# A change to a kernel

A Trainium2 kernel in Tile for eight cores. Each change is traced through the code before it is run; then its result is given, and at the end why.

## The inputs

From the reference program:

~~~python
D_MODEL = 1024
BATCH = 1
SEQ = 256
DEPTH = 2
EPS = 1e-6
POOL_WINDOWS = (2, 4, 8, 16)
N_POOL_GROUPS = len(POOL_WINDOWS)
POOL_GROUP_DIM = D_MODEL // N_POOL_GROUPS
HEAD_DIM = 64
HEADS_PER_GROUP = D_MODEL // HEAD_DIM
DILATED_PATTERNS = ((128, 1), (512, 4), (2048, 16))
N_ATT_GROUPS = len(DILATED_PATTERNS)
N_HEADS_TOTAL = N_ATT_GROUPS * HEADS_PER_GROUP
Q_WIDTH = N_HEADS_TOTAL * HEAD_DIM
KV_WIDTH = 2 * Q_WIDTH
MERGED_WIDTH = HEADS_PER_GROUP * HEAD_DIM
QBLK = 128
NEG_INF = -1e30
N_BUCKETS = 32
MAX_EXACT = N_BUCKETS // 2
MAX_DISTANCE = 2048
D_FF_DENSE = ((8 * D_MODEL // 3 + 255) // 256) * 256
N_EXPERTS = 8
TOP_K = 2
D_FF_EXPERT = 7 * D_MODEL // 2
MOE_BLOCK = 256
N_A_LAYERS = DEPTH // 2
N_B_LAYERS = DEPTH - N_A_LAYERS
N_DENSE = (DEPTH + 1) // 2
N_MOE = DEPTH // 2
kernel_name = "yoco_pool_dilated_moe_hybrid"
_drawn_inputs = setup_float32
def setup_float32(seed: int = 0) -> dict:
    key = jax.random.key(0)
    ks = jax.random.split(key, 20)
    def nrm(k, shape, fan_in):
        return jax.random.normal(k, shape, jnp.float32) * (fan_in ** -0.5)
    def gain(k, shape):
        return 1.0 + 0.05 * jax.random.normal(k, shape, jnp.float32)
    return {
        "x": jax.random.normal(ks[0], (BATCH, SEQ, D_MODEL), jnp.float32),
        "a_norm": gain(ks[1], (N_A_LAYERS, D_MODEL)),
        "a_proj": nrm(ks[2], (N_A_LAYERS, N_POOL_GROUPS, POOL_GROUP_DIM, POOL_GROUP_DIM), POOL_GROUP_DIM),
        "a_scale": gain(ks[3], (N_A_LAYERS, D_MODEL)),
        "kv_norm": gain(ks[4], (D_MODEL,)),
        "w_kv": nrm(ks[5], (D_MODEL, KV_WIDTH), D_MODEL),
        "b_norm": gain(ks[6], (N_B_LAYERS, D_MODEL)),
        "w_q": nrm(ks[7], (N_B_LAYERS, D_MODEL, Q_WIDTH), D_MODEL),
        "w_o": nrm(ks[8], (N_B_LAYERS, MERGED_WIDTH, D_MODEL), MERGED_WIDTH),
        "rel_bias": 0.5 * jax.random.normal(ks[9], (N_BUCKETS, N_HEADS_TOTAL), jnp.float32),
        "ffn_norm": gain(ks[10], (DEPTH, D_MODEL)),
        "dense_w_gate": nrm(ks[11], (N_DENSE, D_MODEL, D_FF_DENSE), D_MODEL),
        "dense_w_up": nrm(ks[12], (N_DENSE, D_MODEL, D_FF_DENSE), D_MODEL),
        "dense_w_down": nrm(ks[13], (N_DENSE, D_FF_DENSE, D_MODEL), D_FF_DENSE),
        "moe_router": nrm(ks[14], (N_MOE, D_MODEL, N_EXPERTS), D_MODEL),
        "moe_w_gate": nrm(ks[15], (N_MOE, N_EXPERTS, D_MODEL, D_FF_EXPERT), D_MODEL),
        "moe_w_up": nrm(ks[16], (N_MOE, N_EXPERTS, D_MODEL, D_FF_EXPERT), D_MODEL),
        "moe_w_down": nrm(ks[17], (N_MOE, N_EXPERTS, D_FF_EXPERT, D_MODEL), D_FF_EXPERT),
        "final_norm": gain(ks[18], (D_MODEL,)),
    }
def setup_float32(seed=0):
    import zlib
    import numpy as np
    out = dict(_drawn_inputs(seed))
    spreads = {}
    factors = {'b_norm': 3.869}
    for name, (base, spread) in spreads.items():
        noise = np.random.default_rng([zlib.crc32(name.encode()), seed]).standard_normal(out[name].shape)
        drawn = base * np.exp(spread * noise) if base else spread * noise
        out[name] = __import__('jax').numpy.asarray(drawn.astype(out[name].dtype))
    for name, factor in factors.items():
        out[name] = (out[name] * factor).astype(out[name].dtype)
    return out
def setup_inputs():
    return {k: jnp.asarray(v).astype(jnp.bfloat16) for k, v in setup_float32(0).items()}
~~~

## The kernel

This version passes the check below. Parts that the changes do not touch are left out, as marked.

~~~python
import math
import numpy as np
import concourse.bass as bass
import concourse.tile as tile
from concourse import mybir
F32 = mybir.dt.float32
BF16 = mybir.dt.bfloat16
F16 = mybir.dt.float16
ACT = mybir.ActivationFunctionType
ALU = mybir.AluOpType
AX = mybir.AxisListType
NCORES = 8
D = 1024
S = 256
EPS = 1e-6
WINDOWS = (2, 4, 8, 16)
NEG = -1e30
FD = 352
FTS = ((0, 128), (128, 128), (256, 96))
FE = 3584
NF = 28
GROUPS = [list(range(8))]
ALL8 = ("core_a", "core_b", "hbm")
def input_shard_spec():
    return {
        "w_o": (None, ALL8, None),
        "dense_w_gate": (None, None, ALL8),
        "dense_w_up": (None, None, ALL8),
        "dense_w_down": (None, ALL8, None),
        "moe_w_gate": (None, ALL8, None, None),
        "moe_w_up": (None, ALL8, None, None),
        "moe_w_down": (None, ALL8, None, None),
    }
def _bf16(a):
    import ml_dtypes
    return np.ascontiguousarray(a).astype(ml_dtypes.bfloat16)
def _bucket(n):
    nf = np.maximum(n, 1).astype(np.float32)
    large = 16 + (np.log(nf / np.float32(16)) / np.float32(math.log(2048 / 16)) * np.float32(16)).astype(np.int32)
    large = np.minimum(large, 31)
    return np.where(n < 16, n, large)
C_ID, C_J, C_UT, C_SEL = 0, 128, 256, 384
NCST = 448
BAND_W = 272
def _constants():
    p = np.arange(128)
    cst = np.zeros((128, NCST), np.float32)
# ... lines 48 to 72 left out
def kernel(tc, ins, outs):
    nc = tc.nc
    V, A, PE, G, SP = nc.vector, nc.scalar, nc.tensor, nc.gpsimd, nc.sync
    out = outs[0]
    pid = nc.partition_id()
# ... lines 78 to 81 left out
    tev_d = nc.dram_tensor("tev_scratch", [2, 3, 384], BF16)
    CAP = 84
    EXTRA = (256 - CAP) // 2
    SYNC = mybir.DependencyInfo(mybir.DependencyClass.Sync, mybir.DependencyReason.DATA)
    import contextlib
    with contextlib.ExitStack() as es:
        wpool = es.enter_context(tc.sbuf_pool(name="wpool", bufs=1))
        pers = es.enter_context(tc.sbuf_pool(name="pers", bufs=1))
        psum = es.enter_context(tc.psum_pool(name="ps", bufs=6))
        psr = es.enter_context(tc.psum_pool(name="psr", bufs=1))
        def bank(dt=F32):
            if dt is F32:
                return psum.tile([128, 512], F32, tag="b", name="b")
            return psum.tile([128, 1024], F16, tag="b", name="bh")
        mg = [wpool.tile([128, 8, 512], BF16, name=f"mg{i}") for i in range(7)]
        mu = [wpool.tile([128, 8, 512], BF16, name=f"mu{i}") for i in range(6)]
        early = wpool.tile([128, 4096], BF16, name="early", tag="mu6")
        cst = pers.tile([128, NCST], F16, name="cst")
        ident = cst[:, C_ID:C_ID + 128]
        gbc = pers.tile([32, 1024], BF16, name="gbc", tag="gbc")
        nhalf = pers.tile([128, 8], F32, name="nhalf")
        gains = pers.tile([128, 5, 8], F32, name="gains")
        resid = [psr.tile([32, 512], F32, name=f"resid{h}") for h in range(2)]
        rt32 = pers.tile([128, 8, 8], F32, name="rt32")
        V.memset(nhalf[:], -0.5)
        invw = pers.tile([128, 8], F32, name="invw")
        for g in range(4):
            V.memset(invw[:, 2 * g:2 * g + 2], 1.0 / WINDOWS[g])
        zz = pers.tile([128, 512], BF16, name="zz")
        V.memset(zz[:], 0.0)
        ones = pers.tile([128, 128], F16, name="ones")
        V.memset(ones[:], 1.0)
        iota = pers.tile([128, 256], F16, name="iota")
        heavy = []
        def weight_dma(out, in_, depth=4):
            ins_ = SP.dma_start(out=out, in_=in_)
            if len(heavy) >= depth:
                tc.add_manual_dep(ins_.ins, heavy[-depth].ins.name, SYNC, reason="bounded backlog")
            heavy.append(ins_)
        def rstd(ss, n, name, pool):
            ms = pool.tile([ss.shape[0], n], F32, name=name + "_ms")
            V.scalar_tensor_tensor(ms[:], ss[:, :, 0], EPS, ss[:, :, 1], ALU.add, ALU.add)
            r = pool.tile([ss.shape[0], n], F32, name=name + "_r")
            G.tensor_tensor(r[:], ms[:], nhalf[0:ss.shape[0], 0:n], ALU.pow)
            return r
        def exchange_partials(part, recv):
            with tc.collective(replica_groups=GROUPS, shared_outs=[recv[:]], sems=1) as cc:
                inc = cc.remote_dma_broadcast_einops(
                    recv[:], part[:], remote_sem=cc.sems[0], rearrange="R (S p) t f -> S (R p) t f")
                cc.wait_inc(cc.sems[0], inc, acquire=[recv[:]])
        def gather_rows(src, dst):
            with tc.collective(replica_groups=GROUPS, shared_outs=[dst[:]], sems=1) as cc:
                inc = cc.remote_dma_broadcast_einops(
                    dst[:], src[:], remote_sem=cc.sems[0], repeat="R (t p) f -> S (R p) t f",
                    sizes={"t": 2, "p": 16})
                cc.wait_inc(cc.sems[0], inc, acquire=[dst[:]])
        def add_received(recv):
            for hf in range(2):
                for t in range(2):
                    mm = PE.matmul(resid[hf][:], lhsT=cst[:, C_SEL + 32 * t:C_SEL + 32 * t + 32],
                                   rhs=recv[:, t, hf * 512:(hf + 1) * 512], start=False, stop=(t == 1),
                                   skip_group_check=True)
            return mm
        def square_sums(ss, pool):
            sq = pool.tile([32, 2, 512], BF16, name="rsq", tag="y")
            for hf in range(2):
                A.activation(sq[:, hf, :], resid[hf][:], ACT.Square, scale=1.0 / 32, accum_out=ss[:, 0, hf:hf + 1])
        def keep_warm(n, after=None):
            with (tc.issue_after(after.ins) if after is not None else contextlib.nullcontext()):
                wb = bank()
                for _ in range(n):
                    PE.matmul(wb[:], lhsT=zz[:, 0:128], rhs=zz[:], start=True, stop=True)
        def buf_e(name):
            return pers.tile([128, 2, 1024], F16, name=name, tag="E4")
        def buf_f(name, dt=F16):
            return pers.tile([128, 2, 1024], dt, name=name, tag="F4")
        with tc.sbuf_pool(name="front", bufs=1) as fr:
            wq = fr.tile([128, 8, 3, 128], BF16, name="wq")
            wk = fr.tile([128, 8, 3, 128], BF16, name="wk")
            wv = fr.tile([128, 8, 3, 128], BF16, name="wv")
            sa_cm = tc.sbuf_pool(name="sa", bufs=1)
            sa = sa_cm.__enter__()
            warm = sa.tile([128, 1], F32, name="warm")
            A.activation(warm[:], nhalf[:, 0:1], ACT.Square)
            x = sa.tile([128, 2, 1024], BF16, name="x")
            for t in range(2):
                SP.dma_start(out=x[:, t, :], in_=ins["x"][0, t * 128:(t + 1) * 128, :])
            grow = sa.tile([40, 128], BF16, name="grow")
# ... lines 170 to 172 left out
            band = sa.tile([128, 4, BAND_W], F16, name="band")
            SP.dma_start(out=cst[:], in_=cst_d[:, :])
            SP.dma_start(out=band[:], in_=band_d[:, :, :])
            proj = sa.tile([128, 8, 256], BF16, name="proj", tag="C4")
            SP.dma_start(out=proj[:], in_=ins["a_proj"][0].rearrange("g (c p) d -> p (g c) d", p=128))
            sbc = early[:, 2304:3328]
            srow = sa.tile([1, 1024], BF16, name="srow")
# ... lines 180 to 182 left out
            relx = sa.tile([33, 3, 2], BF16, name="relx")
            V.memset(relx[32:33, :, :], NEG)
            dg = sa.tile([128, 8, FD], BF16, name="dg")
            du = sa.tile([128, 8, FD], BF16, name="du")
# ... lines 187 to 189 left out
            dd = sa.tile([128, 3, 1024], BF16, name="dd")
            SP.dma_start(out=dd[:, 0:2, :], in_=ins["dense_w_down"][0, 0:256, :].rearrange("(k p) f -> p k f", p=128))
            SP.dma_start(out=dd[0:96, 2, :], in_=ins["dense_w_down"][0, 256:352, :])
            xm = fr.tile([32, 1024], BF16, name="xm")
# ... lines 194 to 197 left out
            rtb = fr.tile([128, 8, 8], BF16, name="rtb")
# ... lines 199 to 208 left out
            wo = fr.tile([128, 1024], BF16, name="wo")
            weight_dma(wo[:], ins["w_o"][0])
            SP.dma_start(out=gbc[:], in_=ins["ffn_norm"][1:2, :].partition_broadcast(32))
            def load_gate_up(i, qs=range(4)):
                for q in qs:
                    for wt, nm in ((mg, "moe_w_gate"), (mu, "moe_w_up")):
                        weight_dma(wt[i][:, 2 * q:2 * q + 2, :],
                                   ins[nm][0, 0, q * 256:(q + 1) * 256, i * 512:(i + 1) * 512].rearrange("(k p) f -> p k f", p=128))
            keep_warm(11)
            ssx = sa.tile([128, 2, 2], F32, name="ssx")
            V.memset(ssx[:], 0.0)
            sqx = sa.tile([128, 2, 1024], F16, name="sqx", tag="A4")
            xn = fr.tile([128, 2, 1024], F16, name="xn", tag="D4")
# ... lines 222 to 236 left out
            gw = sa.tile([128, 8], F32, name="gw")
# ... lines 238 to 243 left out
            projs = fr.tile([128, 8, 256], F16, name="projs")
            gq = fr.tile([128, 8], F32, name="gq")
# ... lines 246 to 250 left out
            pooledT = fr.tile([128, 8, 256], F16, name="pooledT")
# ... lines 252 to 263 left out
            hg = sa.tile([128, 8, 256], F16, name="hg", tag="C4")
            sqh = sa.tile([128, 8, 256], BF16, name="sqh", tag="A4")
# ... lines 266 to 279 left out
            hdn = sa.tile([128, 3, 256], F16, name="hdn")
            rh = sa.tile([128, 256], F32, name="rh")
            gu = {}
            def gate_up(i, parts=(0, 1)):
                f0, fw = FTS[i]
                gu.setdefault(i, {})
                for j in parts:
                    w = (dg, du)[j]
                    ps_ = gu[i][j] = bank()
                    for k in range(8):
                        PE.matmul(ps_[0:fw, 0:256], lhsT=w[:, k, f0:f0 + fw], rhs=hg[:, k, :],
                                  start=(k == 0), stop=(k == 7))
            def act_mul(i):
                f0, fw = FTS[i]
                gp_, up_ = gu[i][0], gu[i][1]
                gs = sa.tile([128, 256], F32, name=f"gs{i}", tag="gs", bufs=2)
                V.tensor_tensor(gs[0:fw, :], gp_[0:fw, 0:256], rh[0:fw, :], ALU.mult)
                A.activation(gs[0:fw, :], gs[0:fw, :], ACT.Silu)
                V.tensor_tensor(hdn[0:fw, i, :], up_[0:fw, 0:256], gs[0:fw, :], ALU.mult)
            warm1 = sa.tile([128, 1], F32, name="warm1")
# ... lines 300 to 305 left out
            mh = sa.tile([128, 2], F32, name="mh")
            V.tensor_scalar(mh[:], ssp[:, 0:2], 1.0 / D, EPS, ALU.mult, ALU.add)
            rcol = sa.tile([128, 2], F32, name="rcol")
            G.tensor_tensor(rcol[:], mh[:], nhalf[:, 0:2], ALU.pow)
            diag = sa.tile([128, 2, 128], F16, name="diag")
# ... lines 311 to 323 left out
            part = fr.tile([128, 2, 1024], F16, name="part", tag="D4")
# ... lines 325 to 337 left out
            inc = cc1.remote_dma_broadcast_einops(recv[:], part[:], remote_sem=cc1.sems[0], rearrange="R (S p) t f -> S (R p) t f")
            cc1.wait_inc(cc1.sems[0], inc, acquire=[recv[:]])
            pm = fr.tile([128, 8, 2, 16], F16, name="pm")
            pview = pooledT[:].rearrange("p c (t s) -> p c t s", t=2)
# ... lines 342 to 364 left out
            bfl = fr.tile([128, 2, 3, 256], BF16, name="bfl")
# ... lines 366 to 368 left out
            mu.append(wpool.tile([128, 8, 512], BF16, name="mu6", tag="mu6"))
# ... lines 370 to 375 left out
            sa_cm.__exit__(None, None, None)
            sc_cm = tc.sbuf_pool(name="sc", bufs=1, reuse_waits="tile")
            sc = sc_cm.__enter__()
            added = add_received(recv)
            h2 = sc.tile([32, 1024], F16, name="h2")
            A.copy(h2[:, 0:512], resid[0][:])
            h2c = V.tensor_copy(h2[:, 512:1024], resid[1][:])
            inc = cc1.remote_dma_broadcast_einops(hx[:], h2[:], remote_sem=cc1.sems[1], repeat="R (t p) f -> S (R p) t f",
                                                  sizes={"t": 2, "p": 16})
            cc1.wait_inc(cc1.sems[1], inc, acquire=[hx[:]])
            cc1_cm.__exit__(None, None, None)
            with tc.issue_after(h2c.ins):
# ... lines 388 to 391 left out
            hnT = sc.tile([128, 8, 256], F16, name="hnT")
# ... lines 393 to 401 left out
            ss2 = sc.tile([128, 2, 2], F32, name="ss2")
            V.memset(ss2[:], 0.0)
            sq2 = sc.tile([128, 2, 1024], BF16, name="sq2")
# ... lines 405 to 407 left out
            diag2 = sc.tile([128, 2, 128], F16, name="diag2")
            for t in range(2):
                V.tensor_scalar(diag2[:, t, :], ident, r2[:, t:t + 1], None, ALU.mult)
            qT = sc.tile([128, 3, 256], F16, name="qT")
            kT = sc.tile([128, 3, 256], F16, name="kT")
            vt = sc.tile([128, 2, 384], F16, name="vt")
            rh2 = sc.tile([128, 256], F32, name="rh2")
            def bias_mm(dst, t, hh, g0, g1):
                w = (t + 1) * 128
                PE.matmul(dst[:, 0:(g1 - g0) * w], lhsT=cst[:, C_J:C_J + 128], rhs=bfl[:, hh, g0:g1, 256 - w:256],
                          start=True, stop=False, skip_group_check=True)
            def qk_mm(dst, o, t, hh, g):
                hs = slice(64 * hh, 64 * hh + 64)
                w = (t + 1) * 128
                PE.matmul(dst[:, o:o + w], lhsT=qT[hs, g, t * 128:(t + 1) * 128], rhs=kT[hs, g, 0:w], start=False, stop=True,
                          skip_group_check=True)
# ... lines 424 to 468 left out
            def softmax_front(t, hh):
                tiles = [lgA[hh][:, 0:512], lgB[hh][:, 0:256]] if t == 1 else [lg0[hh][:, 0:384]]
                nm2 = sc.tile([128, 2], F32, name=f"nm{t}{hh}")
# ... lines 472 to 474 left out
                if t == 1:
                    nm1 = sc.tile([128, 1], F32, name=f"nmx{t}{hh}")
                    last = V.tensor_tensor(nm1[:], nm2[:, 0:1], nm2[:, 1:2], ALU.min)
                    nmx = nm1[:]
                P = sc.tile([128, 768], F16, name=f"P{t}{hh}")
                psm = sc.tile([128, 2], F32, name=f"psm{t}{hh}")
# ... lines 481 to 487 left out
            def vchain(t, hh, prev):
                o = 768 if t == 1 else 384
                P, psm = Ps[t, hh], sums[t, hh]
                with (tc.issue_after(prev.ins) if prev is not None else contextlib.nullcontext()):
                    tot = psm[:, 0:1]
                    if t == 1:
                        pst = sc.tile([128, 1], F32, name=f"pst{t}{hh}")
                        V.tensor_tensor(pst[:], psm[:, 0:1], psm[:, 1:2], ALU.add)
                        tot = pst[:]
                    pri = sc.tile([128, 1], F32, name=f"pri{t}{hh}")
                    V.reciprocal(pri[:], tot)
                    return V.tensor_scalar(P[:, 0:o], P[:, 0:o], pri[:], None, ALU.mult)
            prev = softmax_front(1, 0)
            with tc.issue_after(prev.ins):
                prev = softmax_front(1, 1)
            with tc.issue_after(prev.ins):
                prev = V.tensor_scalar(vt[:, 0, :], vps[0][:, 0:384], r2[:, 0:1], None, ALU.mult)
            prev = vchain(1, 0, prev)
            with tc.issue_after(prev.ins):
                prev = softmax_front(0, 0)
            prev = vchain(1, 1, prev)
            with tc.issue_after(prev.ins):
                prev = V.tensor_scalar(vt[:, 1, :], vps[1][:, 0:384], r2[:, 1:2], None, ALU.mult)
            with tc.issue_after(prev.ins):
                prev = softmax_front(0, 1)
            prev = vchain(0, 0, prev)
            prev = vchain(0, 1, prev)
            oT = sc.tile([128, 256], F16, name="oT")
            ob = {}
            for t, hh in units:
                hs = slice(64 * hh, 64 * hh + 64)
                nk = t + 1
                P = Ps[t, hh]
                ptp = bank(F16)
                for b in range(3 * nk):
                    PE.transpose(ptp[:, b * 128:(b + 1) * 128], P[:, b * 128:(b + 1) * 128], ident)
                PT = sc.tile([128, 768], F16, name=f"PT{t}{hh}", tag="PT", bufs=2)
                (V.tensor_copy if hh == 0 else A.copy)(PT[:, 0:384 * nk], ptp[:, 0:384 * nk])
                if hh == 0:
                    ob[t] = bank()
                op = ob[t]
                for b in range(3 * nk):
                    g, kt = b // nk, b % nk
                    PE.matmul(op[hs, 0:128], lhsT=vt[:, kt, g * 128 + 64 * hh:g * 128 + 64 * hh + 64],
                              rhs=PT[:, b * 128:(b + 1) * 128], start=(b == 0), stop=(b == 3 * nk - 1))
                if hh == 1:
                    A.copy(oT[:, t * 128:(t + 1) * 128], op[:, 0:128])
            part2 = fr.tile([128, 2, 1024], F16, name="part2", tag="D4")
            recv2 = buf_e("recv2")
            for t in (1, 0):
                for hf in range(2):
                    dp = bank()
                    PE.matmul(dp[:], lhsT=oT[:, t * 128:(t + 1) * 128], rhs=wo[:, hf * 512:(hf + 1) * 512], start=True, stop=True)
                    (V.tensor_copy if hf == 0 else A.copy)(part2[:, t, hf * 512:(hf + 1) * 512], dp[:])
            hx3 = buf_f("hx3")
            ge = pers.tile([128, 2, 2], F32, name="ge")
            cc2_cm = tc.collective(replica_groups=GROUPS, shared_outs=[recv2[:], hx3[:], ge[:]], sems=3)
            cc2 = cc2_cm.__enter__()
            inc = cc2.remote_dma_broadcast_einops(recv2[:], part2[:], remote_sem=cc2.sems[0], rearrange="R (S p) t f -> S (R p) t f")
            cc2.wait_inc(cc2.sems[0], inc, acquire=[recv2[:]])
            keep_warm(9)
            add_received(recv2)
            sc_cm.__exit__(None, None, None)
        with tc.sbuf_pool(name="back", bufs=1, reuse_waits="tile") as bk:
            md = [[bk.tile([128, 4, 512], BF16, name=f"md{h}{i}") for i in range(7)] for h in range(2)]
# ... lines 553 to 558 left out
            h3 = bk.tile([32, 1024], F32, name="h3", tag="t4")
            h3g = bk.tile([32, 1024], F16, name="h3g", tag="h3g")
            identf = bk.tile([32, 32], F32, name="identf")
            V.tensor_copy(identf[:], cst[0:32, C_ID:C_ID + 32])
            ss3 = bk.tile([32, 1, 2], F32, name="ss3")
            sq3 = bk.tile([32, 2, 512], BF16, name="sq3", tag="y")
            def sq_act(hf):
                A.activation(sq3[:, hf, :], resid[hf][:], ACT.Square, scale=1.0 / 32, accum_out=ss3[:, 0, hf:hf + 1])
            sq_act(0)
            V.tensor_copy(h3[:, 512:1024], resid[1][:])
            A.copy(h3[:, 0:512], resid[0][:])
            V.tensor_tensor(h3g[:, 0:512], h3[:, 0:512], gbc[:, 0:512], ALU.mult)
            sq_act(1)
            r3 = rstd(ss3, 1, "r3", bk)
            with tc.issue_after(nc.cur_bb.bb.instructions[-2]):
                h3gl = V.tensor_tensor(h3g[:, 512:1024], h3[:, 512:1024], gbc[:, 512:1024], ALU.mult)
            h3p = bank()
            for k in (4, 5, 6, 7, 0, 1, 2, 3):
                PE.transpose(h3p[:, k * 32:(k + 1) * 32], h3[:, k * 128:(k + 1) * 128], identf[:])
            h3T = bk.tile([128, 8, 32], F32, name="h3T", tag="xsT")
            A.copy(h3T[:].rearrange("p a b -> p (a b)"), h3p[:, 0:256])
            lp = bank()
            for k in range(8):
                PE.matmul(lp[0:32, 0:8], lhsT=h3T[:, k, :], rhs=rt32[:, k, :], start=(k == 0), stop=(k == 7))
            gate = bk.tile([32, 8, 2], F32, name="gate")
            top = bk.tile([32, 8], F32, name="top")
            V.max(top[:], lp[0:32, 0:8])
            nv1 = bk.tile([32, 1], F32, name="nv1")
            V.tensor_scalar(nv1[:], top[:, 0:1], r3[:], -1.0, ALU.mult, ALU.mult)
            ee = bk.tile([32, 8], F32, name="ee")
            A.activation(ee[:], lp[0:32, 0:8], ACT.Exp, bias=nv1[:], scale=r3[:])
            V.tensor_scalar(gate[:, :, 1], top[:], 0.0, r3[:], ALU.mult, ALU.add)
            gm = bk.tile([32, 8], F32, name="gm")
            gsum = bk.tile([32, 1], F32, name="gsum")
            V.scalar_tensor_tensor(gm[:], lp[0:32, 0:8], top[:, 1:2], ee[:], ALU.is_ge, ALU.mult, accum_out=gsum[:])
            gri = bk.tile([32, 1], F32, name="gri")
            V.reciprocal(gri[:], gsum[:])
            V.tensor_scalar(gate[:, :, 0], gm[:], gri[:], None, ALU.mult)
            warm2 = bk.tile([32, 1], F32, name="warm2")
            A.activation(warm2[:], ee[:, 0:1], ACT.Silu)
            inc1 = cc2.remote_dma_broadcast_einops(ge[:], gate[:], remote_sem=cc2.sems[2],
                                                   rearrange="R (t p) S c -> S (R p) t c", sizes={"t": 2, "p": 16})
            inc0 = cc2.remote_dma_broadcast_einops(
                hx3[:], h3g[:], remote_sem=cc2.sems[1], repeat="R (t p) f -> S (R p) t f", sizes={"t": 2, "p": 16})
            cc2.wait_inc(cc2.sems[2], inc1, acquire=[ge[:]])
            cc2.wait_inc(cc2.sems[1], inc0, acquire=[hx3[:]])
            cc2_cm.__exit__(None, None, None)
            keep_warm(12)
            mk = bk.tile([128, 2], F16, name="mk")
            V.tensor_scalar(mk[:], ge[:, :, 0], 0.0, None, ALU.is_gt)
            cp = bank()
            PE.matmul(cp[:, 0:2], lhsT=cst[:, C_UT:C_UT + 128], rhs=mk[:], start=True, stop=False, skip_group_check=True)
            PE.matmul(cp[:, 1:2], lhsT=ones[:], rhs=mk[:, 0:1], start=False, stop=True, skip_group_check=True)
            key = bk.tile([128, 2], F32, name="key")
            V.tensor_tensor(key[:], cp[:, 0:2], mk[:], ALU.mult)
            cnt = bank()
            for t in range(2):
                PE.matmul(cnt[0:1, 0:1], lhsT=ones[:, 0:1], rhs=mk[:, t:t + 1], start=(t == 0), stop=(t == 1))
            over = bk.tile([1, 1], F32, name="over")
            V.tensor_scalar(over[:], cnt[0:1, 0:1], float(CAP + EXTRA), None, ALU.is_gt)
            cnt_i = bk.tile([1, 1], mybir.dt.int32, name="cnt_i")
            V.scalar_tensor_tensor(cnt_i[:], cnt[0:1, 0:1], float(CAP), over[:], ALU.is_gt, ALU.add)
            keep_warm(4)
            fbc = pers.tile([32, 1024], BF16, name="fbc", tag="gbc")
            weight_dma(fbc[:], ins["final_norm"][None, :].partition_broadcast(32))
            part3 = bk.tile([128, 2, 1024], F16, name="part3")
            MX = max(CAP, EXTRA)
            Pm = bk.tile([128, 2, MX], F16, name="Pm")
            Pg = bk.tile([128, 2, MX], F16, name="Pg")
            xsT = bk.tile([128, 8, MX], F16, name="xsT", tag="xsT")
            gT = bk.tile([MX, 256], F16, name="gT")
            hm = bk.tile([128, NF, MX], F16, name="hm")
            y = bk.tile([MX, 1024], F16, name="y", tag="y")
            yTs = [bk.tile([128, 4, CAP], F16, name="yT0", tag="t4"), bk.tile([128, 4, CAP], F16, name="yT1")]
            regs = []
            ENGS = (mybir.EngineType.PE, mybir.EngineType.DVE, mybir.EngineType.Activation)
            def gate_up_pass(lo, n):
                slots = iota[:, lo:lo + n]
                for t in range(2):
                    V.tensor_scalar(Pm[:, t, 0:n], slots, key[:, t:t + 1], ge[:, t, 1:2], ALU.is_equal, ALU.mult)
                for q in range(2):
                    xp = bank()
                    for di in range(4):
                        d = 4 * q + di
                        for t in range(2):
                            PE.matmul(xp[:, di * n:(di + 1) * n], lhsT=hx3[:, t, d * 128:(d + 1) * 128], rhs=Pm[:, t, 0:n],
                                      start=(t == 0), stop=(t == 1))
                    (V.tensor_copy if q == 0 else A.copy)(xsT[:, 4 * q:4 * q + 4, 0:n], xp[:, 0:4 * n].rearrange("p (a b) -> p a b", a=4))
                for t in range(2):
                    V.tensor_scalar(Pg[:, t, 0:n], slots, key[:, t:t + 1], ge[:, t, 0:1], ALU.is_equal, ALU.mult)
                for b in range(7):
                    gg, uu = bank(), bank()
                    for ps_, wt in ((gg, mg), (uu, mu)):
                        for fi in range(4):
                            o = fi * n
                            for k in range(8):
                                PE.matmul(ps_[:, o:o + n], lhsT=wt[b][:, k, fi * 128:fi * 128 + 128], rhs=xsT[:, k, 0:n],
                                          start=(k == 0), stop=(k == 7))
                    sg = bk.tile([128, 4 * MX], F16, tag="sg", name=f"sg{lo}{b}", bufs=2)
                    A.activation(sg[:, 0:4 * n], gg[:, 0:4 * n], ACT.Silu)
                    V.tensor_tensor(hm[:, b * 4:(b + 1) * 4, 0:n], sg[:, 0:4 * n].rearrange("p (a b) -> p a b", a=4),
                                    uu[:, 0:4 * n].rearrange("p (a b) -> p a b", a=4), ALU.mult)
                    if b == 1 and lo == 0:
                        regs.append(nc.values_load(cnt_i[0:1, 0:1], engines=tuple(ENGS), min_val=0, max_val=2))
                    if b == 0:
                        gp = bank(F16)
                        for t in range(2):
                            PE.transpose(gp[0:n, t * 128:(t + 1) * 128], Pg[:, t, 0:n], ident)
                        V.tensor_copy(gT[0:n, :], gp[0:n, 0:256])
            def extra_pass(lo, n):
                gate_up_pass(lo, n)
                for hf in range(2):
                    h0 = hf * 512
                    yp = bank()
                    for f in range(NF):
                        PE.matmul(yp[0:n, :], lhsT=hm[:, f, 0:n], rhs=md[hf][f // 4][:, f % 4, :], start=(f == 0), stop=(f == NF - 1))
                    A.copy(y[0:n, h0:h0 + 512], yp[0:n, :])
                    for t in range(2):
                        dp = bank()
                        PE.matmul(dp[:], lhsT=gT[0:n, t * 128:(t + 1) * 128], rhs=y[0:n, h0:h0 + 512], start=True, stop=True)
                        V.tensor_tensor(part3[:, t, h0:h0 + 512], part3[:, t, h0:h0 + 512], dp[:], ALU.add)
            gate_up_pass(0, CAP)
            n = CAP
            FW = 18
            def ws(yp, hf, f0, f1):
                for f in range(f0, f1):
                    for d in range(4):
                        mm = PE.matmul(yp[:, d * n:(d + 1) * n], lhsT=md[hf][f // 4][:, f % 4, d * 128:(d + 1) * 128],
                                       rhs=hm[:, f, 0:n], start=False, stop=(f == f1 - 1), skip_group_check=True)
                return mm
            def zeroed():
                yp = bank()
                PE.matmul(yp[:, 0:4 * n], lhsT=zz[:, 0:128], rhs=zz[:, 0:4 * n], start=True, stop=False, skip_group_check=True)
                return yp
            def scatter(hf):
                h0 = hf * 512
                for t in range(2):
                    dp = bank()
                    PE.matmul(dp[:], lhsT=gT[0:n, t * 128:(t + 1) * 128], rhs=y[0:n, h0:h0 + 512], start=True, stop=True)
                    (V.tensor_copy if t == 0 else A.copy)(part3[:, t, h0:h0 + 512], dp[:])
            yp0 = zeroed()
            ws(yp0, 0, 0, NF)
            tc.switch_hint({e: regs[0] for e in ENGS}, 3, "extra")
            V.tensor_copy(yTs[0][:].rearrange("p a b -> p (a b)"), yp0[:, 0:4 * n])
            ypt = zeroed()
            mm = ws(ypt, 1, 0, 8)
            with tc.issue_after(mm.ins):
                yt = bank(F16)
                for d in range(4):
                    PE.transpose(yt[0:n, d * 128:(d + 1) * 128], yTs[0][:, d, :], ident)
            A.copy(y[0:n, 0:512], yt[0:n, 0:512])
            mm = ws(ypt, 1, 8, FW)
            V.tensor_copy(yTs[1][:].rearrange("p a b -> p (a b)"), ypt[:, 0:4 * n])
            with tc.issue_after(mm.ins):
                scatter(0)
            yp1 = bank()
            for f in range(FW, NF):
                PE.matmul(yp1[0:n, :], lhsT=hm[:, f, 0:n], rhs=md[1][f // 4][:, f % 4, :], start=(f == FW), stop=False, skip_group_check=True)
                if f == NF - 4:
                    for d in range(4):
                        PE.matmul(yp1[0:n, d * 128:(d + 1) * 128], lhsT=yTs[1][:, d, :], rhs=ident, start=False, stop=False, skip_group_check=True)
            A.copy(y[0:n, 512:1024], yp1[0:n, :])
            scatter(1)
            for arm in tc.Switch({e: regs[0] for e in ENGS}, 3, "extra"):
                for j in range(arm):
                    extra_pass(CAP + j * EXTRA, EXTRA)
            recv3 = buf_e("recv3")
            exchange_partials(part3, recv3)
            add_received(recv3)
            ss4 = bk.tile([32, 1, 2], F32, name="ss4")
            square_sums(ss4, bk)
            r4 = rstd(ss4, 1, "r4", bk)
            fo32 = bk.tile([32, 512], F32, name="fo32", tag="t4")
            fo = bk.tile([32, 1024], BF16, name="fo", tag="h3g")
            V.tensor_tensor(fo32[:], resid[1][:], fbc[:, 512:1024], ALU.mult)
            V.scalar_tensor_tensor(fo[:, 0:512], resid[0][:], r4[:], fbc[:, 0:512], ALU.mult, ALU.mult)
            A.activation(fo[:, 512:1024], fo32[:], ACT.Copy, scale=r4[:])
            fin = buf_f("fin", BF16)
            with tc.collective(replica_groups=GROUPS, shared_outs=[fin[:]], sems=2) as cc:
                incs = [cc.remote_dma_broadcast_einops(fin[:, t, :], fo[16 * t:16 * t + 16, :], remote_sem=cc.sems[t],
                                                       repeat="R p f -> S (R p) f") for t in range(2)]
                for t in range(2):
                    cc.wait_inc(cc.sems[t], incs[t], acquire=[fin[:, t, :]])
            for t in range(2):
                SP.dma_start(out=out[0, t * 128:(t + 1) * 128, :], in_=fin[:, t, :])
~~~

## The check

Each version is built for the chip and then run in the instruction-level simulator with its race detector on. The run must end, and the outputs must be finite and agree with the reference within bounds. A version can fail by a data race, a semaphore race, a deadlock, NaN or inf, wrong values, a read of memory that it has not written, or a refusal by the build. The simulator fills memory that was never written with NaN and refuses most reads of bytes that still belong to an earlier tile. Tile gives a tile its slot at its first write; tiles of one tag take their slots in the order in which the code first writes them, while other ready work may be reordered; a deadlock over slots is found when the kernel is built. The race detector takes semaphore waits and drains, with what follows from them, as order. Queue order serves between TensorE's matmuls and transposes, except in the row-tile case below; on another engine it does not order a compute instruction's write after an earlier compute instruction's read, whatever the distance. It also counts as data races, when nothing orders them, two engines on one PSUM bank and 32-partition quadrant, reads included; two matmuls from different row tiles of one tiling mode into one bank and quadrant; and two Pool instructions in which different Q7 cores both read or both write the same 16 partitions, the cores being counted from each operand's start partition. A wait on an engine's compute instruction covers its earlier compute instructions. Most reads of SBUF or PSUM bytes last written under another tensor's name are refused, padding included.

## Change 1, to the kernel above

~~~diff
--- before.py
+++ after.py
@@ -540,7 +540,7 @@
                     PE.matmul(dp[:], lhsT=oT[:, t * 128:(t + 1) * 128], rhs=wo[:, hf * 512:(hf + 1) * 512], start=True, stop=True)
                     (V.tensor_copy if hf == 0 else A.copy)(part2[:, t, hf * 512:(hf + 1) * 512], dp[:])
             hx3 = buf_f("hx3")
-            ge = pers.tile([128, 2, 2], F32, name="ge")
+            ge = pers.tile([128, 2, 9], F32, name="ge")
             cc2_cm = tc.collective(replica_groups=GROUPS, shared_outs=[recv2[:], hx3[:], ge[:]], sems=3)
             cc2 = cc2_cm.__enter__()
             inc = cc2.remote_dma_broadcast_einops(recv2[:], part2[:], remote_sem=cc2.sems[0], rearrange="R (S p) t f -> S (R p) t f")
@@ -580,93 +580,84 @@
             lp = bank()
             for k in range(8):
                 PE.matmul(lp[0:32, 0:8], lhsT=h3T[:, k, :], rhs=rt32[:, k, :], start=(k == 0), stop=(k == 7))
-            gate = bk.tile([32, 8, 2], F32, name="gate")
+            gate = bk.tile([32, 9], F32, name="gate")
             top = bk.tile([32, 8], F32, name="top")
             V.max(top[:], lp[0:32, 0:8])
             nv1 = bk.tile([32, 1], F32, name="nv1")
             V.tensor_scalar(nv1[:], top[:, 0:1], r3[:], -1.0, ALU.mult, ALU.mult)
             ee = bk.tile([32, 8], F32, name="ee")
             A.activation(ee[:], lp[0:32, 0:8], ACT.Exp, bias=nv1[:], scale=r3[:])
-            V.tensor_scalar(gate[:, :, 1], top[:], 0.0, r3[:], ALU.mult, ALU.add)
+            V.tensor_copy(gate[:, 8:9], r3[:])
             gm = bk.tile([32, 8], F32, name="gm")
             gsum = bk.tile([32, 1], F32, name="gsum")
             V.scalar_tensor_tensor(gm[:], lp[0:32, 0:8], top[:, 1:2], ee[:], ALU.is_ge, ALU.mult, accum_out=gsum[:])
             gri = bk.tile([32, 1], F32, name="gri")
             V.reciprocal(gri[:], gsum[:])
-            V.tensor_scalar(gate[:, :, 0], gm[:], gri[:], None, ALU.mult)
+            V.tensor_scalar(gate[:, 0:8], gm[:], gri[:], None, ALU.mult)
             warm2 = bk.tile([32, 1], F32, name="warm2")
             A.activation(warm2[:], ee[:, 0:1], ACT.Silu)
             inc1 = cc2.remote_dma_broadcast_einops(ge[:], gate[:], remote_sem=cc2.sems[2],
-                                                   rearrange="R (t p) S c -> S (R p) t c", sizes={"t": 2, "p": 16})
+                                                   repeat="R (t p) c -> S (R p) t c", sizes={"t": 2, "p": 16})
             inc0 = cc2.remote_dma_broadcast_einops(
                 hx3[:], h3g[:], remote_sem=cc2.sems[1], repeat="R (t p) f -> S (R p) t f", sizes={"t": 2, "p": 16})
             cc2.wait_inc(cc2.sems[2], inc1, acquire=[ge[:]])
             cc2.wait_inc(cc2.sems[1], inc0, acquire=[hx3[:]])
             cc2_cm.__exit__(None, None, None)
-            keep_warm(12)
+            keep_warm(9)
             mk = bk.tile([128, 2], F16, name="mk")
-            V.tensor_scalar(mk[:], ge[:, :, 0], 0.0, None, ALU.is_gt)
+            go = bk.tile([128, 2], F32, name="go")
+            V.tensor_scalar(mk[:].unsqueeze(2), ge[:, :, bass.ds(pid, 1)], 0.0, None, ALU.is_gt)
             cp = bank()
             PE.matmul(cp[:, 0:2], lhsT=cst[:, C_UT:C_UT + 128], rhs=mk[:], start=True, stop=False, skip_group_check=True)
             PE.matmul(cp[:, 1:2], lhsT=ones[:], rhs=mk[:, 0:1], start=False, stop=True, skip_group_check=True)
             key = bk.tile([128, 2], F32, name="key")
             V.tensor_tensor(key[:], cp[:, 0:2], mk[:], ALU.mult)
-            cnt = bank()
-            for t in range(2):
-                PE.matmul(cnt[0:1, 0:1], lhsT=ones[:, 0:1], rhs=mk[:, t:t + 1], start=(t == 0), stop=(t == 1))
-            over = bk.tile([1, 1], F32, name="over")
-            V.tensor_scalar(over[:], cnt[0:1, 0:1], float(CAP + EXTRA), None, ALU.is_gt)
-            cnt_i = bk.tile([1, 1], mybir.dt.int32, name="cnt_i")
-            V.scalar_tensor_tensor(cnt_i[:], cnt[0:1, 0:1], float(CAP), over[:], ALU.is_gt, ALU.add)
             keep_warm(4)
             fbc = pers.tile([32, 1024], BF16, name="fbc", tag="gbc")
             weight_dma(fbc[:], ins["final_norm"][None, :].partition_broadcast(32))
-            part3 = bk.tile([128, 2, 1024], F16, name="part3")
+            part3 = [bk.tile([128, 2, 512], F16, name=f"part3{h}") for h in range(2)]
             MX = max(CAP, EXTRA)
-            Pm = bk.tile([128, 2, MX], F16, name="Pm")
-            Pg = bk.tile([128, 2, MX], F16, name="Pg")
-            xsT = bk.tile([128, 8, MX], F16, name="xsT", tag="xsT")
             gT = bk.tile([MX, 256], F16, name="gT")
             hm = bk.tile([128, NF, MX], F16, name="hm")
             y = bk.tile([MX, 1024], F16, name="y", tag="y")
             yTs = [bk.tile([128, 4, CAP], F16, name="yT0", tag="t4"), bk.tile([128, 4, CAP], F16, name="yT1")]
-            regs = []
-            ENGS = (mybir.EngineType.PE, mybir.EngineType.DVE, mybir.EngineType.Activation)
-            def gate_up_pass(lo, n):
-                slots = iota[:, lo:lo + n]
+            def select(P, lo, n, col):
                 for t in range(2):
-                    V.tensor_scalar(Pm[:, t, 0:n], slots, key[:, t:t + 1], ge[:, t, 1:2], ALU.is_equal, ALU.mult)
+                    V.tensor_scalar(P[:, t, :], iota[:, lo:lo + n], key[:, t:t + 1], (ge[:, t, 8:9] if col else go[:, t:t + 1]), ALU.is_equal, ALU.mult)
+            def gather_slots(Pm, xsT, n):
                 for q in range(2):
                     xp = bank()
                     for di in range(4):
                         d = 4 * q + di
                         for t in range(2):
-                            PE.matmul(xp[:, di * n:(di + 1) * n], lhsT=hx3[:, t, d * 128:(d + 1) * 128], rhs=Pm[:, t, 0:n],
+                            PE.matmul(xp[:, di * n:(di + 1) * n], lhsT=hx3[:, t, d * 128:(d + 1) * 128], rhs=Pm[:, t, :],
                                       start=(t == 0), stop=(t == 1))
-                    (V.tensor_copy if q == 0 else A.copy)(xsT[:, 4 * q:4 * q + 4, 0:n], xp[:, 0:4 * n].rearrange("p (a b) -> p a b", a=4))
-                for t in range(2):
-                    V.tensor_scalar(Pg[:, t, 0:n], slots, key[:, t:t + 1], ge[:, t, 0:1], ALU.is_equal, ALU.mult)
+                    (V.tensor_copy if q == 0 else A.copy)(xsT[:, 4 * q:4 * q + 4, :], xp[:, 0:4 * n].rearrange("p (a b) -> p a b", a=4))
+            def gate_up(xsT, Pg, n, tag):
                 for b in range(7):
                     gg, uu = bank(), bank()
                     for ps_, wt in ((gg, mg), (uu, mu)):
                         for fi in range(4):
                             o = fi * n
                             for k in range(8):
-                                PE.matmul(ps_[:, o:o + n], lhsT=wt[b][:, k, fi * 128:fi * 128 + 128], rhs=xsT[:, k, 0:n],
+                                PE.matmul(ps_[:, o:o + n], lhsT=wt[b][:, k, fi * 128:fi * 128 + 128], rhs=xsT[:, k, :],
                                           start=(k == 0), stop=(k == 7))
-                    sg = bk.tile([128, 4 * MX], F16, tag="sg", name=f"sg{lo}{b}", bufs=2)
+                    sg = bk.tile([128, 4 * MX], F16, tag="sg", name=f"sg{tag}{b}", bufs=2)
                     A.activation(sg[:, 0:4 * n], gg[:, 0:4 * n], ACT.Silu)
                     V.tensor_tensor(hm[:, b * 4:(b + 1) * 4, 0:n], sg[:, 0:4 * n].rearrange("p (a b) -> p a b", a=4),
                                     uu[:, 0:4 * n].rearrange("p (a b) -> p a b", a=4), ALU.mult)
-                    if b == 1 and lo == 0:
-                        regs.append(nc.values_load(cnt_i[0:1, 0:1], engines=tuple(ENGS), min_val=0, max_val=2))
                     if b == 0:
                         gp = bank(F16)
                         for t in range(2):
-                            PE.transpose(gp[0:n, t * 128:(t + 1) * 128], Pg[:, t, 0:n], ident)
+                            PE.transpose(gp[0:n, t * 128:(t + 1) * 128], Pg[:, t, :], ident)
                         V.tensor_copy(gT[0:n, :], gp[0:n, 0:256])
-            def extra_pass(lo, n):
-                gate_up_pass(lo, n)
+            def extra_pass(lo, n, first):
+                ex = pers.tile([128, 12, n], F16, name=f"ex{lo}", tag="E4")
+                xsT, Pm, Pg = ex[:, 0:8, :], ex[:, 8:10, :], ex[:, 10:12, :]
+                select(Pm, lo, n, 1)
+                select(Pg, lo, n, 0)
+                gather_slots(Pm, xsT, n)
+                gate_up(xsT, Pg, n, lo)
                 for hf in range(2):
                     h0 = hf * 512
                     yp = bank()
@@ -676,8 +667,27 @@
                     for t in range(2):
                         dp = bank()
                         PE.matmul(dp[:], lhsT=gT[0:n, t * 128:(t + 1) * 128], rhs=y[0:n, h0:h0 + 512], start=True, stop=True)
-                        V.tensor_tensor(part3[:, t, h0:h0 + 512], part3[:, t, h0:h0 + 512], dp[:], ALU.add)
-            gate_up_pass(0, CAP)
+                        if first:
+                            V.tensor_copy(part3[hf][:, t, :], dp[:])
+                        else:
+                            V.tensor_tensor(part3[hf][:, t, :], part3[hf][:, t, :], dp[:], ALU.add)
+            Pm = bk.tile([128, 2, CAP], F16, name="Pm")
+            Pg = bk.tile([128, 2, CAP], F16, name="Pg")
+            xsT = bk.tile([128, 8, CAP], F16, name="xsT", tag="xsT")
+            select(Pm, 0, CAP, 1)
+            gather_slots(Pm, xsT, CAP)
+            V.tensor_copy(go[:].unsqueeze(2), ge[:, :, bass.ds(pid, 1)])
+            select(Pg, 0, CAP, 0)
+            gate_up(xsT, Pg, CAP, "m")
+            mka = bk.tile([128, 2, 8], F16, name="mka")
+            V.tensor_scalar(mka[:], ge[:, :, 0:8], 0.0, None, ALU.is_gt)
+            cnt = bank()
+            for t in range(2):
+                PE.matmul(cnt[0:1, 0:8], lhsT=ones[:, 0:1], rhs=mka[:, t, :], start=(t == 0), stop=(t == 1))
+            cmax = bk.tile([1, 1], F32, name="cmax")
+            V.tensor_reduce(cmax[:], cnt[0:1, 0:8], AX.X, ALU.max)
+            cnt_i = bk.tile([1, 1], mybir.dt.int32, name="cnt_i")
+            V.tensor_copy(cnt_i[:], cmax[:])
             n = CAP
             FW = 18
             def ws(yp, hf, f0, f1):
@@ -691,14 +701,13 @@
                 PE.matmul(yp[:, 0:4 * n], lhsT=zz[:, 0:128], rhs=zz[:, 0:4 * n], start=True, stop=False, skip_group_check=True)
                 return yp
             def scatter(hf):
-                h0 = hf * 512
                 for t in range(2):
                     dp = bank()
-                    PE.matmul(dp[:], lhsT=gT[0:n, t * 128:(t + 1) * 128], rhs=y[0:n, h0:h0 + 512], start=True, stop=True)
-                    (V.tensor_copy if t == 0 else A.copy)(part3[:, t, h0:h0 + 512], dp[:])
+                    mm = PE.matmul(dp[:], lhsT=gT[0:n, t * 128:(t + 1) * 128], rhs=y[0:n, hf * 512:(hf + 1) * 512], start=True, stop=True)
+                    (V.tensor_copy if t == 0 else A.copy)(part3[hf][:, t, :], dp[:])
+                return mm
             yp0 = zeroed()
             ws(yp0, 0, 0, NF)
-            tc.switch_hint({e: regs[0] for e in ENGS}, 3, "extra")
             V.tensor_copy(yTs[0][:].rearrange("p a b -> p (a b)"), yp0[:, 0:4 * n])
             ypt = zeroed()
             mm = ws(ypt, 1, 0, 8)
@@ -709,8 +718,23 @@
             A.copy(y[0:n, 0:512], yt[0:n, 0:512])
             mm = ws(ypt, 1, 8, FW)
             V.tensor_copy(yTs[1][:].rearrange("p a b -> p (a b)"), ypt[:, 0:4 * n])
+            recv3_t = pers.tile([128, 2, 2, 512], F16, name="recv3", tag="E4")
+            recv3 = [recv3_t[:, h, :, :] for h in range(2)]
+            fin = buf_f("fin", BF16)
+            cc_cm = tc.collective(replica_groups=GROUPS, shared_outs=[recv3_t[:], fin[:]], sems=4)
+            cc = cc_cm.__enter__()
+            def send(hf):
+                inc = cc.remote_dma_broadcast_einops(recv3[hf], part3[hf][:], remote_sem=cc.sems[hf],
+                                                     rearrange="R (S p) t f -> S (R p) t f")
+                cc.wait_inc(cc.sems[hf], inc, acquire=[recv3[hf]])
+            def add3(hf):
+                for t in range(2):
+                    mm = PE.matmul(resid[hf][:], lhsT=cst[:, C_SEL + 32 * t:C_SEL + 32 * t + 32], rhs=recv3[hf][:, t, :],
+                                   start=False, stop=(t == 1), skip_group_check=True)
+                return mm
             with tc.issue_after(mm.ins):
                 scatter(0)
+            send(0)
             yp1 = bank()
             for f in range(FW, NF):
                 PE.matmul(yp1[0:n, :], lhsT=hm[:, f, 0:n], rhs=md[1][f // 4][:, f % 4, :], start=(f == FW), stop=False, skip_group_check=True)
@@ -718,26 +742,48 @@
                     for d in range(4):
                         PE.matmul(yp1[0:n, d * 128:(d + 1) * 128], lhsT=yTs[1][:, d, :], rhs=ident, start=False, stop=False, skip_group_check=True)
             A.copy(y[0:n, 512:1024], yp1[0:n, :])
-            scatter(1)
-            for arm in tc.Switch({e: regs[0] for e in ENGS}, 3, "extra"):
-                for j in range(arm):
-                    extra_pass(CAP + j * EXTRA, EXTRA)
-            recv3 = buf_e("recv3")
-            exchange_partials(part3, recv3)
-            add_received(recv3)
+            last = scatter(1)
             ss4 = bk.tile([32, 1, 2], F32, name="ss4")
-            square_sums(ss4, bk)
-            r4 = rstd(ss4, 1, "r4", bk)
-            fo32 = bk.tile([32, 512], F32, name="fo32", tag="t4")
+            sq4 = bk.tile([32, 2, 512], BF16, name="sq4", tag="sq4")
+            fo32 = bk.tile([32, 1024], F32, name="fo32", tag="t4")
             fo = bk.tile([32, 1024], BF16, name="fo", tag="h3g")
-            V.tensor_tensor(fo32[:], resid[1][:], fbc[:, 512:1024], ALU.mult)
-            V.scalar_tensor_tensor(fo[:, 0:512], resid[0][:], r4[:], fbc[:, 0:512], ALU.mult, ALU.mult)
-            A.activation(fo[:, 512:1024], fo32[:], ACT.Copy, scale=r4[:])
-            fin = buf_f("fin", BF16)
-            with tc.collective(replica_groups=GROUPS, shared_outs=[fin[:]], sems=2) as cc:
-                incs = [cc.remote_dma_broadcast_einops(fin[:, t, :], fo[16 * t:16 * t + 16, :], remote_sem=cc.sems[t],
+            def norm_half(hf):
+                hs = slice(hf * 512, hf * 512 + 512)
+                A.activation(sq4[:, hf, :], resid[hf][:], ACT.Square, scale=1.0 / 32, accum_out=ss4[:, 0, hf:hf + 1])
+                V.tensor_tensor(fo32[:, hs], resid[hf][:], fbc[:, hs], ALU.mult)
+            def norm_end(name):
+                r4 = rstd(ss4, 1, name, bk)
+                V.tensor_scalar(fo[:, 0:768], fo32[:, 0:768], r4[:], None, ALU.mult)
+                A.activation(fo[:, 768:1024], fo32[:, 768:1024], ACT.Copy, scale=r4[:])
+            def share(sems):
+                incs = [cc.remote_dma_broadcast_einops(fin[:, t, :], fo[16 * t:16 * t + 16, :], remote_sem=sems[t],
                                                        repeat="R p f -> S (R p) f") for t in range(2)]
                 for t in range(2):
-                    cc.wait_inc(cc.sems[t], incs[t], acquire=[fin[:, t, :]])
+                    cc.wait_inc(sems[t], incs[t], acquire=[fin[:, t, :]])
+            for hf in range(2):
+                with tc.issue_after(last.ins):
+                    last = add3(hf)
+                if hf == 0:
+                    send(1)
+                    keep_warm(8, last)
+                norm_half(hf)
+            norm_end("r4")
+            share(cc.sems[2:4])
+            cc_cm.__exit__(None, None, None)
+            nreg = nc.values_load(cnt_i[0:1, 0:1], min_val=0, max_val=256)
+            with tc.If(nreg > CAP, preferred_fallthrough_block=False):
+                extra_pass(CAP, EXTRA, True)
+                with tc.If(nreg > CAP + EXTRA):
+                    extra_pass(CAP + EXTRA, EXTRA, False)
+                recv3_t = pers.tile([128, 2, 2, 512], F16, name="recv3x", tag="E4")
+                recv3 = [recv3_t[:, h, :, :] for h in range(2)]
+                with tc.collective(replica_groups=GROUPS, shared_outs=[recv3_t[:], fin[:]], sems=4) as cc:
+                    for hf in range(2):
+                        send(hf)
+                    for hf in range(2):
+                        add3(hf)
+                        norm_half(hf)
+                    norm_end("r4x")
+                    share(cc.sems[2:4])
             for t in range(2):
                 SP.dma_start(out=out[0, t * 128:(t + 1) * 128, :], in_=fin[:, t, :])
~~~

### Trace

1. The diff, hunk by hunk.
 - `ge` grows from [128,2,2] to [128,2,9] F32.
 - `gate` becomes [32,9]: eight gates and r3 in column 8. Its send becomes a `repeat`, on cc2.sems[2].
 - `mk` is read through `bass.ds(pid, 1)`; `go` is new; the early count is removed.
 - `part3` is split in two halves. `Pm`, `Pg` and `xsT` are sized CAP.
 - `extra_pass` gets `ex` (tag E4) and a `first` flag, with helpers `select`, `gather_slots` and `gate_up`.
 - `mka`, `cnt`, `cmax`, `cnt_i` are computed after the main gate/up pass.
 - `recv3_t` (E4) and `fin` (F4) are both declared before a four-semaphore collective that now encloses both partial sends and the final share.
 - `sq4` gets its own tag, and `fo32` grows to [32,1024] under t4.
 - The Switch goes. An `If` after the share recomputes with `extra_pass`, exchanges again and shares `fin` again.

2. Gate exchange. Does the new layout match? Source `R (t p) c`, t=2, p=16, is 32 rows by 9; destination `S (R p) t c` is 128 x 2 x 9. `gate[:, 0:8]` is written from `gm`, and `gate[:, 8:9]` by `V.tensor_copy(gate[:, 8:9], r3[:])`, so all nine columns have a writer. Each core takes its own expert with `ds(pid, 1)`. The shapes agree: [128,2,1] against `mk[:].unsqueeze(2)`.

3. `go`. Is it read before it is written? `select(Pm, 0, CAP, 1)` uses column 8 of `ge` and leaves `go` alone. `V.tensor_copy(go[:].unsqueeze(2), ge[:, :, bass.ds(pid, 1)])` precedes `select(Pg, 0, CAP, 0)`. Both pointer scalars, `key` and `go`, are F32 and so share a dtype, as the Trainium skill requires of two in one instruction. Closed.

4. Count. `mka` is [128,2,8] F16; two matmuls with start at t=0 and stop at t=1 fill cnt[0:1,0:8]. The reduction takes a maximum along the free axis over 8 values. The conversion to int32 is of an integer at most 256. All cores hold all gates, so each gets the same `nreg` and takes the same branch; the collective within the `If` is therefore entered by all or none.

5. Name rebinding. `send`, `add3` and `share` use `cc` and `recv3` of the enclosing function. Inside the `If` both names are rebound before the calls, so the calls use the new collective and `recv3x`. The redefinition of `gate_up` comes after the earlier dense calls. Correct.

6. Semaphores. sems[0] and sems[1] carry the halves, sems[2:4] the two rows of `fin`. Each semaphore has one increment source per collective, and the wait uses the returned `inc`. No two sends share one.

7. Accumulation into `resid`. `add3` adds with start=False, as `add_received` did. In the `If`, `part3` is overwritten by `V.tensor_copy(part3[hf][:, t, :], dp[:])` when `first`, so only the extra rows' contribution is added a second time. For two extra passes the second adds into `part3`. The sum is right.

8. Tag E4, bufs=1. The order of first writes is `recv`, `recv2`, `recv3_t`, `ex84`, `ex170`, `recv3x`. `recv3_t` is last read by the two `add3` calls before the `If`; `ex` is last read in `gate_up`, before `recv3x`. Size: `ex` holds 12 x 86 x 2 = 2064 bytes against 4096. No tile is read after its successor's first write.

9. Tags y, t4, h3g, xsT. `y` is written again in `extra_pass`, and `sq4` has left that tag, so nothing follows `y`. `yT0` is read by its transposes before `fo32`'s first write; `h3g` is read by the send of inc0 before `fo`. `fo32` at 4096 bytes equals h3's 4096. `xsT` in the extra pass lives in `ex`. These hold.

10. Tag F4, bufs=1. `buf_f` is `pers.tile([128, 2, 1024], dt, name=name, tag="F4")` in `pers`, which has `bufs=1`. `hx3 = buf_f("hx3")` and `fin = buf_f("fin", BF16)` therefore share one slot. Who reads `hx3` last? `gather_slots` has `lhsT=hx3[:, t, d * 128:(d + 1) * 128]`. The main call `gather_slots(Pm, xsT, CAP)` precedes `fin`. But `extra_pass` also calls `gather_slots(Pm, xsT, n)`, with lo = 84 and lo = 170, inside the `If`, which is written after `share(cc.sems[2:4])`.

11. Consequence. A tile's release depends on all its accessors, so the slot of `hx3` is free only after the matmuls in the `If`. `fin` is first written by the `share` before the `If`, and is a shared output of that collective. So the write of `fin` needs the release of `hx3`, which needs the reads in the `If`.

12. Can the `If` run first? It is scheduled as a discrete unit, and cannot be interleaved with what is outside. Within it, `add3` accumulates into `resid` after `norm_half` has read it, `part3` is rewritten after the first sends, `norm_end` rewrites `fo` after the first share has sent it, and `share` writes `fin` again. So the `If` must follow the first share, on the data of `fo` alone. The first share waits for the slot held by `hx3`. The cycle is: first share, slot F4, release of `hx3`, `If`, first share.

13. Does the branch being untaken matter? The instructions in the `If` are traced whatever `nreg` is, and count as accessors when slots are assigned at build. The old text had no such cycle: its Switch with `extra_pass` stood before `fin = buf_f("fin", BF16)` and its collective.

14. Remaining spots. The new SBUF growth is small: `sq4` 2048 bytes, `mka` and `go` tens of bytes, with the full total not formable from the printed lines. `norm_half` reads each `resid` half after its `add3`. The F16 and F32 operands are of legal kinds.

15. Weighing. Everything but F4 closes. The slot cycle is certain on every schedule, since the `If` must follow the first share on its data, and is met when the build schedules `fin`. If the builder instead handed the slot over early, the extra pass would read another tile's bytes, but release by all accessors makes the deadlock the forecast.

Verdict before the run: it deadlocks (chance of passing: 6 in 100).

### Result

The version deadlocked.

~~~text
concourse.bass_interp.DeadlockException: Deadlock detected!
Tile fin_1736 (needed by I-1737, InstRemoteDMABroadcastHostgenTriggerAnt from kernel.py::725) is waiting for a slot of tag 'F4' of pool 'pers' (bufs=1); all of that tag's slots are held by hx3_860.
If the tiles on a line above must be live at the same time, raise bufs= for their tag or give some of them another tag.
Core 0, ins I-1745, InstRemoteDMABroadcastHostgenTriggerAnt from kernel.py::727 deadlocked waiting for instruction I-1737, InstRemoteDMABroadcastHostgenTriggerAnt from kernel.py::725 to complete in instruction I-1745
Core 0, ins I-1746, InstRemoteWaitInc from kernel.py::729 deadlocked waiting for instruction I-1745, InstRemoteDMABroadcastHostgenTriggerAnt from kernel.py::727 to complete in instruction I-1746
Core 0, ins I-1746, InstRemoteWaitInc from kernel.py::729 deadlocked waiting for instruction I-1737, InstRemoteDMABroadcastHostgenTriggerAnt from kernel.py::725 to complete in instruction I-1746
Core 0, ins I-1773, InstMatmult from kernel.py::732 deadlocked waiting for instruction I-1746, InstRemoteWaitInc from kernel.py::729 to complete in instruction I-1773
Core 0, ins I-1773, InstMatmult from kernel.py::732 deadlocked waiting for instruction I-1737, InstRemoteDMABroadcastHostgenTriggerAnt from kernel.py::725 to complete in instruction I-1773
Core 0, ins I-1774, InstMatmult from kernel.py::732 deadlocked waiting for instruction I-1746, InstRemoteWaitInc from kernel.py::729 to complete in instruction I-1774
Core 0, ins I-1774, InstMatmult from kernel.py::732 deadlocked waiting for instruction I-1737, InstRemoteDMABroadcastHostgenTriggerAnt from kernel.py::725 to complete in instruction I-1774
Core 0, ins I-1774, InstMatmult from kernel.py::732 deadlocked waiting for instruction I-1773, InstMatmult from kernel.py::732 to start in instruction I-1774
[cut]
~~~

## Trying a fix

Steps 10 to 13 found it: fin_1736 waits for the one F4 slot held by hx3_860, which extra_pass reads inside the If. The message places the wait earlier than step 11: I-1737, kernel.py::725, is cc_cm.__enter__(), before I-1745's send. fin needs bytes apart from hx3.

~~~diff
--- before.py
+++ after.py
@@ -672,7 +672,6 @@
                         else:
                             V.tensor_tensor(part3[hf][:, t, :], part3[hf][:, t, :], dp[:], ALU.add)
-            Pm = bk.tile([128, 2, CAP], F16, name="Pm")
-            Pg = bk.tile([128, 2, CAP], F16, name="Pg")
-            xsT = bk.tile([128, 8, CAP], F16, name="xsT", tag="xsT")
+            mx = bk.tile([128, 12, CAP], F16, name="mx", tag="xsT")
+            xsT, Pm, Pg = mx[:, 0:8, :], mx[:, 8:10, :], mx[:, 10:12, :]
             select(Pm, 0, CAP, 1)
             gather_slots(Pm, xsT, CAP)
@@ -721,5 +720,5 @@
             recv3_t = pers.tile([128, 2, 2, 512], F16, name="recv3", tag="E4")
             recv3 = [recv3_t[:, h, :, :] for h in range(2)]
-            fin = buf_f("fin", BF16)
+            fin = bk.tile([128, 2, 1024], BF16, name="fin", tag="xsT")
             cc_cm = tc.collective(replica_groups=GROUPS, shared_outs=[recv3_t[:], fin[:]], sems=4)
             cc = cc_cm.__enter__()
@@ -745,10 +744,9 @@
             last = scatter(1)
             ss4 = bk.tile([32, 1, 2], F32, name="ss4")
-            sq4 = bk.tile([32, 2, 512], BF16, name="sq4", tag="sq4")
             fo32 = bk.tile([32, 1024], F32, name="fo32", tag="t4")
             fo = bk.tile([32, 1024], BF16, name="fo", tag="h3g")
             def norm_half(hf):
                 hs = slice(hf * 512, hf * 512 + 512)
-                A.activation(sq4[:, hf, :], resid[hf][:], ACT.Square, scale=1.0 / 32, accum_out=ss4[:, 0, hf:hf + 1])
+                A.activation(y[0:32, hs], resid[hf][:], ACT.Square, scale=1.0 / 32, accum_out=ss4[:, 0, hf:hf + 1])
                 V.tensor_tensor(fo32[:, hs], resid[hf][:], fbc[:, hs], ALU.mult)
             def norm_end(name):
~~~

Tag xsT now passes from h3T to mx to fin; mx is last read in the main gate_up, before the collective opens, and the If uses ex instead. Space: 4096 bytes replace xsT 1344, Pm and Pg 672 and sq4 2048, so 32 bytes are added. The squares are discarded, and y is free after scatter. The If with its collective was never reached and may hide a second fault; a pass is still likelier. Chance of passing: 70 in 100.

The patched version passed the check.

The patched version passed, which bears out that `fin` needed bytes apart from `hx3`; it was not run on a chip. The patch cures the fault for the check and keeps the whole change. It gives up `sq4`'s own bytes, so the squares must follow the scatter matmuls that read `y`. They came after those already, since the first `add3` is issued after `last`. The opening now also waits for `mx`'s last readers. The count of 32 added bytes above leaves out padding: with each tile padded to a multiple of 32 bytes per partition, `Pm` and `Pg` held 704 bytes, and the patch adds none. The move of the squares into `y` was not tested alone. What is printed does not tell whether `nreg` exceeded `CAP`, so the pass shows that the `If` builds, not that its body was executed.

## Why change 1 failed

The rule that decides it: a tile's slot is released only after all its accessors, those in a branch included, and a tile in `shared_outs` needs its slot when the collective opens.

In the kernel before the change the matmuls that read `hx3` stood in `gate_up_pass`, whose last calls, in a Switch, came ahead of `fin = buf_f("fin", BF16)`.

On a chip. The build stops while the instructions are being ordered, so no program exists and nothing reaches a chip.

The trace in hindsight. Steps 10 to 12 decided it.

Step 11 is false in "`fin` is first written by the `share` before the `If`": the message has `fin` needed already at the collective's opening. Step 12 repeats it with "The first share waits for the slot held by `hx3`"; the opening waits first, and `send(0)`'s broadcast behind it. The cycle closes either way.

Step 13's answer, that the untaken branch counts all the same, is borne out, since the build stopped. Step 1 is false in "`mk` is read through `bass.ds(pid, 1)`": it is `ge` that is read so, and `mk` is what is written; nothing turns on it. Step 5's line on the dense `gate_up` calls rested on left-out lines.

To carry over. When a change moves a rarely taken pass behind a collective, list every tile that pass still reads, and check that no tile of a one-slot tag, including one named in `shared_outs` at the collective's opening, must take that slot earlier.
